# A change to a kernel

A Trainium2 kernel in Tile. Each change is traced through the code before it is run; then its result is given, and at the end why.

## The inputs

From the reference program:

~~~python
D_MODEL = 1024
BATCH = 1
SEQ = 512
DEPTH = 2
EPS = 1e-6
SSD_HEAD_DIM = 64
SSD_INNER = D_MODEL
SSD_HEADS = SSD_INNER // SSD_HEAD_DIM
SSD_GROUPS = 2
SSD_STATE = 128
SSD_CONV = 4
SSD_CHUNK = 128
SSD_XBC = SSD_INNER + 2 * SSD_GROUPS * SSD_STATE
MLA_HEADS = D_MODEL // 128
MLA_NOPE = 128
MLA_ROPE = 64
MLA_V = 128
MLA_Q_LORA = D_MODEL // 2
MLA_KV_LORA = D_MODEL // 4
MLA_QBLOCK = 128
ROPE_THETA = 10000.0
GDN_HEAD_K = 128
GDN_HEAD_V = 128
GDN_V_HEADS = D_MODEL // GDN_HEAD_V
GDN_QK_HEADS = GDN_V_HEADS // 2
GDN_CONV = 4
GDN_CHUNK = 64
GDN_QK = GDN_QK_HEADS * GDN_HEAD_K
GDN_VW = GDN_V_HEADS * GDN_HEAD_V
GDN_QKV = 2 * GDN_QK + GDN_VW
N_BRANCH = 3
D_FF = 4 * D_MODEL
IN_SIZES = (SSD_INNER, SSD_XBC, SSD_HEADS, MLA_Q_LORA, MLA_KV_LORA, MLA_ROPE,
            GDN_QKV, GDN_VW, GDN_V_HEADS, GDN_V_HEADS, N_BRANCH * D_MODEL)
kernel_name = 'hybrid_ssd_mla_gdn_parallel_block'
~~~

The reference program's inputs, by name, type and shape:

~~~text
x: float32 [1, 512, 1024]
positions: int32 [1, 512]
norm1_g: float32 [2, 1024]
w_in: float32 [2, 1024, 9568]
ssd_conv_w: float32 [2, 4, 1536]
ssd_conv_b: float32 [2, 1536]
ssd_dt_bias: float32 [2, 16]
ssd_a_log: float32 [2, 16]
ssd_d: float32 [2, 16]
ssd_norm_g: float32 [2, 1024]
mla_q_norm_g: float32 [2, 512]
mla_w_uq: float32 [2, 512, 1536]
mla_kv_norm_g: float32 [2, 256]
mla_w_ukv: float32 [2, 256, 2048]
gdn_conv_w: float32 [2, 4, 2048]
gdn_dt_bias: float32 [2, 8]
gdn_a_log: float32 [2, 8]
gdn_norm_g: float32 [2, 128]
w_ssd_out: float32 [2, 1024, 1024]
w_mla_out: float32 [2, 1024, 1024]
w_gdn_out: float32 [2, 1024, 1024]
w_out: float32 [2, 1024, 1024]
norm2_g: float32 [2, 1024]
w_up: float32 [2, 1024, 4096]
w_down: float32 [2, 4096, 1024]
final_norm_g: float32 [1024]
~~~

## The kernel

This version passes the check below. Parts that the changes do not touch are left out, as marked.

~~~python
import itertools
from contextlib import ExitStack, contextmanager
import numpy as np
import concourse.bass as bass
import concourse.tile as tile
from concourse import mybir
from concourse._compat import with_exitstack
F32 = mybir.dt.float32
F32R = mybir.dt.float32r
BF16 = mybir.dt.bfloat16
I32 = mybir.dt.int32
AF = mybir.ActivationFunctionType
ALU = mybir.AluOpType
AX = mybir.AxisListType
PSUM = bass.MemoryType.PSUM
DRAM = bass.MemoryType.DRAM
P = 128
S = 512
T = S // P
D = 1024
KD = D // P
EPS = 1e-6
O_SZ, O_XBC, O_DT, O_CQ, O_CKV, O_KR = 0, 1024, 2560, 2576, 3088, 3344
O_GQ, O_GK, O_GV, O_GZ, O_GB, O_GA, O_GATE = 3408, 3920, 4432, 5456, 6480, 6488, 6496
NBLK = 6
HALVES = (slice(0, S // 2), slice(S // 2, S))
PARAMS = ('gdn_conv_w', 'ssd_conv_w', 'ssd_conv_b', 'norm1_g', 'ssd_norm_g', 'mla_q_norm_g', 'mla_kv_norm_g',
          'gdn_norm_g', 'norm2_g')
ROWS = ('ssd_dt_bias', 'gdn_dt_bias', 'ssd_a_log', 'gdn_a_log', 'ssd_d')
# ... lines 30 to 50 left out
def hybrid_kernel(ctx, tc, a, out, depth=2, taps=None):
# ... lines 52 to 54 left out
    def mk(pl, shape, dt, tag, bufs=None):
        return pl.tile(shape, dt, tag=tag, name=f"{tag}_{next(uid)}", bufs=bufs)
    def tap(name, ap):
        if taps and name in taps:
            sync.dma_start(taps[name], ap)
    def f32(ap):
        return ap.bitcast(F32)
    def bc_mid(ap, n):
        sh = list(ap.shape)
        return ap.unsqueeze(1).to_broadcast([sh[0], n] + sh[1:])
    def bc_last(ap, n):
        sh = list(ap.shape)
        return ap.unsqueeze(len(sh)).to_broadcast(sh + [n])
    cst = ctx.enter_context(tc.tile_pool(name="cst", bufs=1))
    sp = ctx.enter_context(tc.tile_pool(name="sp", bufs=1))
    wp = ctx.enter_context(tc.tile_pool(name="wp", bufs=4))
    lp = ctx.enter_context(tc.tile_pool(name="lp", bufs=1))
    ps_acc = ctx.enter_context(tc.tile_pool(name="ps_acc", bufs=4, space=PSUM))
    ps_sm = ctx.enter_context(tc.tile_pool(name="ps_sm", bufs=3, space=PSUM))
    dr = ctx.enter_context(tc.tile_pool(name="dr", bufs=1, space=DRAM))
    def acc_bank():
        return mk(ps_acc, [P, 512], F32, "acc")
    def y_bank():
        return mk(ps_sm, [P, 512], F32, "yt", 1)
    def sm_bank():
        return mk(ps_sm, [P, 512], F32, "sm")
    cm = a["cmats"]
    ct = mk(cst, [P, NBLK * P + 80], F32, "ct")
    def blk(i):
        return ct[:, i * P : (i + 1) * P]
# ... lines 85 to 95 left out
    def load_constants():
        sync.dma_start(ct[:, P : NBLK * P], cm[:, P : NBLK * P])
        sync.dma_start(inv_c, cm[:, (NBLK + 2) * P : (NBLK + 2) * P + 2])
        dve.tensor_copy(id_b, ident)
    def rope_tables(pl):
        am = mk(pl, [P, 2 * P], F32, "qh", 3)
        sync.dma_start(am, cm[:, NBLK * P : (NBLK + 2) * P])
# ... lines 103 to 124 left out
        act.activation(cosT, nn, AF.Sin)
    def split_half(raw, hold=None):
        n = raw.shape[1]
        hi, lo = hold or (mk(wp, [P, n], F32R, "whi"), mk(wp, [P, n], F32R, "wlo"))
        with tc.high_priority():
            act.copy(hi, raw)
            dve.tensor_tensor(lo, raw, f32(hi), ALU.subtract)
        return hi, lo
    def weights(w2d, c0, n, K, hold=None):
        kt = min(1024 // n, K // P)
        step = 512 // n
        for k0 in range(0, K // P, kt):
            raw = mk(wp, [P, kt * n], F32, "wraw", 2)
            sync.dma_start(raw.rearrange("p (k n) -> p k n", n=n),
                           w2d[k0 * P : (k0 + kt) * P, c0 : c0 + n].rearrange("(k p) n -> p k n", p=P))
            for q in range(0, kt, step):
                hi, lo = split_half(raw[:, q * n : (q + step) * n], hold and hold[k0 + q])
                v = lambda x: x.rearrange("p (k n) -> p k n", n=n)
                yield k0 + q, v(hi), v(lo)
    def mm3(o, ah, al, bh, bl, start, stop, more=False):
        pe.matmul(o, ah, bh, start=start, stop=False, skip_group_check=more)
        pe.matmul(o, ah, bl, start=False, stop=False, skip_group_check=more)
        pe.matmul(o, al, bh, start=False, stop=stop, skip_group_check=more)
    def dense_F(gen, cols, K, xh, xl, mid=None, banks=None):
        pss = banks or [acc_bank() for _ in cols]
        last = K // P - 1
        if mid:
            gen = list(gen)
            for i, hf in enumerate(HALVES):
                for ps, c in zip(pss, cols):
                    for k0, wh, wl in gen:
                        for k in range(wh.shape[1]):
                            kk = k0 + k
                            mm3(ps[:, hf], wh[:, k, c], wl[:, k, c], xh[kk][:, hf], xl[kk][:, hf], kk == 0, kk == last)
                if i == 0:
                    mid()
            return pss
        for k0, wh, wl in gen:
            for ps, c in zip(pss, cols):
                for k in range(wh.shape[1]):
                    a_, b_ = wh[:, k, c], wl[:, k, c]
                    mm3(ps[: a_.shape[1], :], a_, b_, xh[k0 + k], xl[k0 + k], k0 + k == 0, k0 + k == last)
        return pss
    def tiles(n):
        return [slice(i, i + P) for i in range(0, n, P)]
    def dense_T(gen, n, K, xh, xl, evac, cols=lambda w: w, mid=None, hook=None):
        pss = [acc_bank()[:, :n] for _ in range(T)]
        last = K // P - 1
        def part(w, ts):
            k0, wh, wl = w
            for t in ts:
                tok = slice(t * P, (t + 1) * P)
                for k in range(wh.shape[1]):
                    kk = k0 + k
                    mm3(pss[t], xh[kk][:, tok], xl[kk][:, tok], cols(wh[:, k, :]), cols(wl[:, k, :]), kk == 0, kk == last)
        if hook:
            gen = list(gen)
            for t in range(T):
                for w in gen:
                    part(w, (t,))
                evac(t, pss[t])
                hook(t)
            return
        if mid:
            lead = [next(gen) for _ in range(4)]
            for w in lead:
                part(w, (0, 1))
            mid()
            for w in lead:
                part(w, (2, 3))
        for w in gen:
            part(w, range(T))
        for t in range(T):
            evac(t, pss[t])
    def split_act(hi, lo, src):
        with tc.high_priority(30):
            act.copy(hi, src)
            dve.tensor_tensor(lo, src, f32(hi), ALU.subtract)
    def split_gain(hi, lo, ps, g):
        act.activation(hi, ps, AF.Copy, scale=g)
        dve.scalar_tensor_tensor(lo, ps, g, f32(hi), ALU.mult, ALU.subtract)
    def rsq(o, ss, scale, eps, exp=None):
        dve.tensor_scalar(o, ss, scale, eps, ALU.mult, ALU.add)
        pool.tensor_tensor(o, o, (exp if exp is not None else nhalf)[:, : o.shape[1]], ALU.pow)
    def silu2(o, x):
        act.activation(o, x, AF.Tanh, scale=0.5)
        dve.scalar_tensor_tensor(o, o, 1.0, x, ALU.add, ALU.mult)
    def hilo_tags(pl, base, n=KD, w=S):
        return ([mk(pl, [P, w], F32R, f"{base}h{k}") for k in range(n)],
                [mk(pl, [P, w], F32R, f"{base}l{k}") for k in range(n)])
    def square(o, x, pl, tag, bufs=2):
        jk = mk(pl, [P, 512], F32, tag, bufs)
        act.activation(jk, x, AF.Square, accum_out=o)
    def row_scale(ss):
        rs = mk(sp, [P, 1], F32, "nrs", 4)
        dve.tensor_tensor(rs, ss[:, 0:1], ss[:, 1:2], ALU.add)
        rsq(rs, rs, 1.0 / D, EPS)
        return rs
    def norm_scale(ts, xs, ssq, pl, tag="xr", bufs=4):
        xr = []
        for t in ts:
            rs = row_scale(ssq[t])
            xr.append(mk(pl, [P, D], F32, tag, bufs))
            dve.tensor_scalar(xr[-1], xs[t], rs, None, ALU.mult)
        return xr
    def norm_turn(ts, xr, gcol, hs, ls):
        n = len(ts)
        tok = slice(ts[0] * P, (ts[-1] + 1) * P)
# ... lines 233 to 245 left out
        yield
    def norm_half(i, xs, ssq, gcol, pl, hs, ls, *tag):
        ts = (2 * i, 2 * i + 1)
        for _ in norm_turn(ts, norm_scale(ts, xs, ssq, pl, *tag), gcol, hs, ls):
            pass
    def load_params(ly):
        pc = mk(sp, [P, 155], F32, "pc", 2)
        prow = mk(sp, [P, 64], F32, "prow", 2)
        if ly == 0:
            act.dma_start(pc, a["pcols"][ly])
        else:
            sync.dma_start(pc, a["pcols"][ly])
            sync.dma_start(prow, a["prows"][ly].partition_broadcast(P))
        return pc, prow
    h_pool = ExitStack()
    hpl = h_pool.enter_context(tc.tile_pool(name="hp", bufs=1, reuse_waits="tile"))
    xpl = hpl
    xt = mk(hpl, [P, T, D], F32, "h")
    xsrc = a["x"][0]
    def in_order(start):
        last = {}
        for i in nc.cur_bb.bb.instructions[start:]:
            if i.engine in last:
                tc.add_manual_dep(i, last[i.engine], mybir.DependencyInfo(mybir.DependencyClass.NoSync, mybir.DependencyReason.DATA),
                                  reason="in_order")
            last[i.engine] = i.name
        return [next(i for i in reversed(nc.cur_bb.bb.instructions) if i.engine == e.engine) for e in (act, dve)]
# ... lines 273 to 276 left out
    def spin(n):
        for i in range(n):
            pe.matmul(ps_warm, warm[:, :P], warm, start=True, stop=True)
    spin(14)
    params = load_params(0)
    xh, xl = hilo_tags(lp, "x")
    first = []
    ssq = [mk(sp, [P, 2], F32, "nss", 4) for t in range(T)]
    def load_x(t):
        for i in range(2):
            hf = slice(i * 512, (i + 1) * 512)
            sync.dma_start(xt[:, t, hf], xsrc[t * P : (t + 1) * P, hf])
    def square_x(t):
        for i in range(2):
            square(ssq[t][:, i : i + 1], xt[:, t, i * 512 : (i + 1) * 512], hpl, "hj")
    def scale_x(*ts):
        return norm_scale(ts, [xt[:, t] for t in range(T)], ssq, hpl)
    def turn_x(xr, *ts):
        return norm_turn(ts, xr, lambda k: params[0][:, 124 + k : 125 + k], xh, xl)
    cq_ps = [acc_bank() for _ in range(T)]
    def first_dense(t, ks):
        tok = slice(t * P, (t + 1) * P)
        for k in ks:
            _, wh, wl = first[k]
            mm3(cq_ps[t], xh[k][:, tok], xl[k][:, tok], wh[:, 0], wl[:, 0], k == 0, k == KD - 1)
    hold = list(zip(*hilo_tags(lp, "y")))
    raws = [mk(hpl, [P, 1024], F32, f"wr{i}") for i in range(4)]
    def load_w(i):
        sync.dma_start(raws[i].rearrange("p (k n) -> p k n", n=512),
                       a["w_in"][0][2 * i * P : (2 * i + 2) * P, O_CQ : O_CQ + 512].rearrange("(k p) n -> p k n", p=P))
    def split_w(i):
        for j in range(2):
            hi, lo = split_half(raws[i][:, j * 512 : (j + 1) * 512], hold[2 * i + j])
            v = lambda x: x.unsqueeze(1)
            first.append((2 * i + j, v(hi), v(lo)))
# ... lines 312 to 321 left out
    xr = scale_x(0)
# ... lines 323 to 333 left out
    xr = scale_x(1)
# ... lines 335 to 345 left out
    xr = scale_x(2, 3)
# ... lines 347 to 357 left out
    for ly in range(depth):
        w_in = a["w_in"][ly]
        pc, prow = params
        gconv = lambda j, c: pc[:, j * 16 + c : j * 16 + c + 1]
        sconv = lambda j, c: pc[:, 64 + j * 12 + c : 64 + j * 12 + c + 1]
        col = lambda i: pc[:, 112 + i : 113 + i]
        sconv_b, g_n1, g_ssd, g_q, g_kv, g_gdn, g_n2 = 0, 12, 20, 28, 32, 34, 35
        @contextmanager
        def behind():
            with ExitStack() as es:
                for i in ends if ly == 0 else ():
                    es.enter_context(tc.issue_after(i))
                yield
        cq_tok = [mk(lp, [P, 512], F32, "mix", 8) for t in range(T)]
        if ly == 0:
            with behind():
                for t in range(T):
                    act.copy(cq_tok[t], cq_ps[t])
            with behind():
                load_constants()
            sync.dma_start(prow, a["prows"][0].partition_broadcast(P))
        else:
            def second_half():
                norm_half(1, [xt[:, t] for t in range(T)], ssq, lambda k: col(g_n1 + k), xpl, xh, xl)
            dense_T(weights(w_in, O_CQ, 512, D), 512, D, xh, xl, lambda t, ps: act.copy(cq_tok[t], ps), mid=second_half)
        h_pool.close()
        mp = ExitStack()
        ml = mp.enter_context(tc.tile_pool(name="ml", bufs=1, reuse_waits="tile"))
        if ly == 0:
            with behind():
                rope_tables(ml)
        sv = mk(ml, [P, T, 32], F32, "sv")
        def step_sizes():
# ... lines 391 to 395 left out
            e0 = act.activation(e1, e1, AF.Exp, scale=-1.0)
            s1 = w24("sps")
            dve.tensor_scalar(s1, e1, 2.0, None, ALU.add)
            dve.reciprocal(s1, s1)
            dve.tensor_tensor(s1, s1, e1, ALU.mult)
            s2 = w24("spq")
            dve.tensor_tensor(s2, s1, s1, ALU.mult)
            dve.tensor_scalar(e1, s2, 1.0 / 15.0, None, ALU.mult)
            for n in (13, 11, 9, 7, 5, 3):
                dve.scalar_tensor_tensor(e1, e1, 1.0 / n, s2, ALU.add, ALU.mult)
            dve.scalar_tensor_tensor(e1, e1, 1.0, s1, ALU.add, ALU.mult)
            dve.tensor_scalar(v, v, 0.0, None, ALU.max)
            spl = w24("spl")
            dve.scalar_tensor_tensor(spl, e1, 2.0, v, ALU.mult, ALU.add)
            aexp = mk(sp, [P, 24], F32, "aexp")
            with tc.issue_after(e0.ins):
                act.activation(aexp, prow[:, 24:48], AF.Exp)
            g24 = mk(sp, [P, T, 24], F32, "g24")
            dve.scalar_tensor_tensor(g24, spl, -1.0, bc_mid(aexp, T), ALU.mult, ALU.mult)
            ps = sm_bank()
            g24f = g24.rearrange("p t n -> p (t n)")
            for i, m in enumerate((incl, gt, ones)):
                pe.matmul(ps[:, i * 96 : (i + 1) * 96], m, g24f, start=True, stop=True)
            dec = mk(sp, [P, 3, T, 24], F32, "dec")
            act.activation(dec.rearrange("p i t n -> p (i t n)"), ps[:, :288], AF.Exp)
# ... lines 421 to 423 left out
            act.activation(beta, sv[:, :, 24:32], AF.Tanh, scale=0.5)
            dve.tensor_scalar(beta, beta, 0.5, 0.5, ALU.mult, ALU.add)
            dtq = mk(sp, [P, T, 16], F32, "dtq")
            q0 = dve.tensor_scalar(dtq, spl[:, :, 0:16], 0.25, None, ALU.mult)
            dsk = mk(sp, [P, 16], F32, "dsk")
            with tc.issue_after(q0.ins):
                dve.tensor_scalar(dsk, prow[:, 48:64], 0.25, None, ALU.mult)
            tap("spl", spl)
            tap("dec", dec)
            tap("beta", beta)
            return dec, ndec, beta, dtq, dsk, g24
        def cum_rows(pl):
            g4 = mk(pl, [P, T, 4, 32], F32, "wk0")
            pool.memset(g4.rearrange("p t a n -> p (t a n)"), 0.0)
            g2 = g24.unsqueeze(2).to_broadcast([P, T, 2, 24])
            dve.tensor_copy(g4[:, :, 0:2, 0:24], g2)
            dve.tensor_scalar(g4[:, :, 2:4, 0:24], g2, -1.0, None, ALU.mult)
            ps = sm_bank()
            for t in range(T):
                pe.matmul(ps[:, t * P : (t + 1) * P], g4[:, t].rearrange("p a n -> p (a n)"), incl, start=True, stop=True)
            hi = mk(pl, [P, S], F32R, "wk1")
            act.copy(hi, ps)
            lo = mk(pl, [P, S], F32R, "wk2")
            dve.tensor_tensor(lo, ps, f32(hi), ALU.subtract)
            W = mk(pl, [P, T, P], F32R, "cw")
            M = mk(pl, [P, T, 4, P], F32R, "cm")
            dve.tensor_copy(W[:64].rearrange("p t m -> p (t m)"), ones[:64, 0:1].to_broadcast([64, S]))
            i4 = ind.unsqueeze(2).to_broadcast([P, 4, P])
            for q, x in ((0, hi), (32, lo)):
                act.copy(W[64 + q : 96 + q].rearrange("p t m -> p (t m)"), f32(x[64 + q : 96 + q]))
                for t in range(T):
                    dve.tensor_tensor(M[q : q + 32, t], bc_mid(f32(x[q : q + 32, t * P : (t + 1) * P]), 4), i4[q : q + 32], ALU.mult)
            for t in range(T):
                act.copy(M[64:, t], i4[64:])
            return W, M
        cum = []
        def seg_exp(pl, o, t, h0):
            w = mk(pl, [P, P], F32R, "sg", 2)
            dve.tensor_scalar(w, f32(cum[0][:, t]), sel[:, h0 // 4 : h0 // 4 + 1], None, ALU.mult)
            ps = sm_bank()
            pe.matmul(ps, w, cum[1][:, t].rearrange("p i l -> p (i l)"), start=True, stop=True)
            of = o.rearrange("p i l -> p (i l)")
            act.activation(of, ps, AF.Relu, scale=-1.0)
            act.activation(of, of, AF.Exp, scale=-1.0)
        mixed = [None] * KD
        def out_proj(w2d, br, yh, yl, pl, part=range(4)):
            for dp in part:
                tg = []
                for ps in dense_F(weights(w_in, O_GATE + br * D + dp * 256, 256, D), tiles(256), D, xh, xl):
                    t_ = mk(pl, [P, S], F32, "cva", 2)
                    act.activation(t_, ps, AF.Tanh, scale=0.5)
                    tg.append(t_)
                for j, ps in enumerate(dense_F(weights(w2d, dp * 256, 256, D), tiles(256), D, yh, yl)):
                    d = 2 * dp + j
                    if mixed[d] is None:
                        mixed[d] = mk(lp, [P, S], F32, "mix", 8)
                        dve.scalar_tensor_tensor(mixed[d], tg[j], 1.0, ps, ALU.add, ALU.mult)
                    else:
                        dve.scalar_tensor_tensor(tg[j], tg[j], 1.0, ps, ALU.add, ALU.mult)
                        dve.tensor_tensor(mixed[d], mixed[d], tg[j], ALU.add)
        def latent(tok, width, gi, nm):
            nk = width // P
            ss = mk(sp, [P, T], F32, "lss")
            for t in range(T):
                jk = mk(ml, [P, width], F32, "pn3", 2)
                act.activation(jk, tok[t], AF.Square, accum_out=ss[:, t : t + 1])
            rs = mk(sp, [P, T], F32, "lrs")
            rsq(rs, ss, 1.0 / width, EPS)
            for t in range(T):
                dve.tensor_scalar(tok[t], tok[t], rs[:, t : t + 1], None, ALU.mult)
            hs, ls = hilo_tags(ml, nm, nk)
            for k in range(nk):
                ps = sm_bank()
                for t in range(T):
                    pe.transpose(ps[:, t * P : (t + 1) * P], tok[t][:, k * P : (k + 1) * P], ident)
                split_gain(hs[k], ls[k], ps, col(gi + k))
            return hs, ls
        ck_tok = [mk(lp, [P, 256], F32, "mix", 8) for t in range(T)]
        kr = mk(ml, [P, T, 2, 64], F32, "qp")
        def ck_out(t, ps):
            act.copy(ck_tok[t], ps[:, :256])
            dve.tensor_copy(kr[:, t], bc_mid(ps[:, 256:320], 2))
            dve.tensor_copy(sv[:, t], ps[:, 320:352])
        with behind():
            dense_T(weights(a["w_ck"][ly], 0, 352, D), 352, D, xh, xl, ck_out)
        cqh, cql = latent(cq_tok, 512, g_q, "cq")
        ckh, ckl = latent(ck_tok, 256, g_kv, "ck")
        def rope(src):
            sw_ = mk(lp, [P, S], F32, "mix", 8)
            for i in range(4):
                act.dma_start(sw_[32 * i : 32 * i + 32], src[32 * (i ^ 1) : 32 * (i ^ 1) + 32])
            ta = mk(lp, [P, S], F32, "mix", 8)
            dve.tensor_tensor(ta, src, cosT, ALU.mult)
            dve.tensor_tensor(sw_, sw_, sinT, ALU.mult)
            dve.tensor_tensor(ta, ta, sw_, ALU.add)
            return ta
        kd = mk(lp, [P, S], F32, "mix", 8)
        ps = sm_bank()
        for t in range(T):
            pe.transpose(ps[:, t * P : (t + 1) * P], kr[:, t].rearrange("p i n -> p (i n)"), ident)
        act.copy(kd, ps)
        kpe = rope(kd)
        kph = mk(ml, [P, S], F32R, "kph")
        kps = mk(ml, [P, S], F32R, "kps")
        act.copy(kph, kpe)
        act.copy(kps[:64], kpe[:64])
        dve.tensor_tensor(kps[64:], kpe[64:], f32(kph[64:]), ALU.subtract)
        pts = [mk(ml, [P, S], F32R, f"pt{i}") for i in range(2)]
        for x in pts:
# ... lines 533 to 536 left out
        scale = (128 + 64) ** -0.5
        yh, yl = hilo_tags(lp, "y")
        for hp in range(4):
            def q_weights():
                for k0 in (0, 2):
                    raw = mk(wp, [P, 768], F32, "wraw", 2)
                    sync.dma_start(raw.rearrange("p (k n) -> p k n", k=2),
                                   a["mla_w_uq"][ly][k0 * P : (k0 + 2) * P, hp * 384 : (hp + 1) * 384].rearrange("(k p) n -> p k n", p=P))
                    for k in range(2):
                        rv = raw[:, k * 384 : (k + 1) * 384].rearrange("p (h n) -> p h n", h=2)
                        hi = mk(wp, [P, 384], F32R, "whi")
                        lo = mk(wp, [P, 384], F32R, "wlo")
# ... lines 549 to 551 left out
                        act.copy(pv(hi), rv[:, :, P:])
                        dve.tensor_tensor(nv(lo), rv[:, :, :P], f32(nv(hi)), ALU.subtract)
                        dve.tensor_tensor(pv(lo), rv[:, :, P:], f32(pv(hi)), ALU.subtract)
                        yield k0 + k, hi.unsqueeze(1), lo.unsqueeze(1)
            *pq, pp = dense_F(q_weights(), tiles(384), 512, cqh, cql)
            def head_tiles(pss, nm, c=None):
                res = []
                for ps in pss:
                    hi = mk(ml, [P, S], F32R, nm + "h", 3)
                    lo = mk(ml, [P, S], F32R, nm + "l", 3)
                    if c is None:
                        split_act(hi, lo, ps)
                    else:
                        act.mul(hi, ps, c)
                        dve.scalar_tensor_tensor(lo, ps, c, f32(hi), ALU.mult, ALU.subtract)
                    res.append((hi, lo))
                return res
            qs = head_tiles(pq, "q", scale)
            qp = mk(ml, [P, S], F32, "qp")
            act.mul(qp, pp, scale)
            qr = rope(qp)
            qd = mk(lp, [P, S], F32, "mix", 8)
            for i in range(2):
                act.dma_start(qd[64 * i : 64 * i + 64], qr[64 * (1 - i) : 64 * (1 - i) + 64])
            qps = [mk(ml, [P, S], F32R, f"qps{j}") for j in range(2)]
            for j in range(2):
                half, other = (slice(64 * i, 64 * i + 64) for i in (j, 1 - j))
                act.copy(qps[j][half], qr[half])
                dve.tensor_tensor(qpl[j][half], qr[half], f32(qps[j][half]), ALU.subtract)
                act.copy(qps[j][other], qd[other])
            wkv = list(weights(a["mla_w_ukv"][ly], hp * 512, 512, 256))
            with tc.high_priority(30):
                ks = head_tiles(dense_F(wkv, [slice(0, P), slice(256, 256 + P)], 256, ckh, ckl), "k")
            vs = [[mk(ml, [P, T, P], F32R, nm, 2) for nm in ("vh", "vl")] for _ in range(2)]
            def ev(t, ps):
                for j in range(2):
                    split_act(*(x[:, t, :] for x in vs[j]), ps[:, j * P : (j + 1) * P])
            dense_T(wkv, 256, 256, ckh, ckl, ev, lambda w: w.rearrange("p (h n) -> p h n", h=2)[:, :, P:])
            for j in range(2):
                qh, ql = qs[j]
                kh, kl = ks[j]
                pn = []
                for t in range(T):
                    n = max(256, (t + 1) * P)
                    tok = slice(t * P, (t + 1) * P)
                    ps = sm_bank()
                    o = ps[:, :n]
                    pe.matmul(o, qh[:, tok], kh[:, :n], start=True, stop=False)
                    pe.matmul(o, qh[:, tok], kl[:, :n], start=False, stop=False)
                    pe.matmul(o, ql[:, tok], kh[:, :n], start=False, stop=False)
                    pe.matmul(o, qps[j][:, tok], kps[:, :n], start=False, stop=False)
                    pe.matmul(o, qpl[j][:, tok], kph[:, :n], start=False, stop=False)
# ... lines 604 to 643 left out
        y_mla = (yh, yl)
        def conv_silu(pl, ps, taps_, bias, o):
            acc = mk(pl, [P, S], F32, "cva", 2)
            with tc.high_priority():
                if bias is None:
                    act.activation(acc, ps, AF.Copy, scale=taps_[3])
                else:
                    act.activation(acc, ps, AF.Identity, scale=taps_[3], bias=bias)
                for d in (1, 2, 3):
                    dve.scalar_tensor_tensor(acc[:, d:], ps[:, : S - d], taps_[3 - d], acc[:, d:], ALU.mult, ALU.add)
                silu2(o, acc)
        def silu_T(pl, c0, o):
            dense_T(weights(w_in, c0, 512, D), 512, D, xh, xl, lambda t, ps: silu2(o[:, t, :], ps))
        bp = ExitStack()
        br = bp.enter_context(tc.tile_pool(name="br", bufs=1, reuse_waits="tile"))
        def ssd_group(g, yh, yl):
            h0 = 8 * g
            xs = mk(br, [P, T, 512], F32, "tok", 5)
# ... lines 662 to 665 left out
            def conv(ps, c, o):
                conv_silu(br, ps, [sconv(j, c) for j in range(4)], col(sconv_b + c), o)
# ... lines 668 to 740 left out
        def gconv_silu(ps, c, o):
            conv_silu(br, ps, [gconv(j, c) for j in range(4)], None, o)
        def key_tiles(c0):
            res = [mk(br, [P, S], F32, "ft", 6) for _ in range(2)]
            for i, ps in enumerate(dense_F(weights(w_in, O_GQ + c0 * P, 256, D), tiles(256), D, xh, xl)):
                gconv_silu(ps, c0 + i, res[i])
            return res
# ... lines 748 to 810 left out
        def gdn_inverses(nts, xs):
            N = [nt.rearrange("p t h n -> p (t h) n") for nt in nts]
            EV = [slice(64 * p_, 64 * p_ + 32) for p_ in range(2)]
            OD = [slice(64 * p_ + 32, 64 * p_ + 64) for p_ in range(2)]
# ... lines 815 to 849 left out
        def gdn_unit(u, kT, ork, cc, cd, Yt, yh, yl):
# ... lines 851 to 853 left out
            for i in range(2):
                sq = mk(br, [P, S], F32, "ft4", 2)
                act.activation(sq, qT[i], AF.Square)
                for t in range(T):
                    pe.matmul(pss[:, i * T + t : i * T + t + 1], sq[:, t * P : (t + 1) * P], ones[:, 0:1], start=True, stop=True)
            ssq = mk(sp, [P, 2, T], F32, "gss", 2)
            dve.tensor_scalar(ssq.rearrange("p i t -> p (i t)"), pss[:, :8], 4.0 * EPS, None, ALU.add)
            rq = mk(sp, [P, 2, T], F32, "grq", 2)
            pool.tensor_tensor(rq.rearrange("p i t -> p (i t)"), ssq.rearrange("p i t -> p (i t)"), nhalf[:, :8], ALU.pow)
            ktok = [mk(br, [P, T, P], F32, "kt", 2) for i in range(2)]
            for i in range(2):
# ... lines 865 to 870 left out
            for i in range(2):
                for j, pj in enumerate(dense_F(weights(w_in, O_GV + (4 * u + 2 * i) * P, 256, D), tiles(256), D, xh, xl)):
                    h = 2 * i + j
                    vf = mk(br, [P, S], F32, "ft4", 2)
# ... lines 875 to 884 left out
            for t in range(T):
                tok = slice(t * P, (t + 1) * P)
                Y = Yt[:, t]
                e = mk(br, [P, 4, P], F32, "eE", 2)
                seg_exp(br, e, t, hd0)
                pg = sm_bank()
                for i in range(2):
                    pe.matmul(pg[:, i * P : (i + 1) * P], kT[i][:, tok], qT[i][:, tok], start=True, stop=True)
                gk = mk(br, [P, 2, P], F32, "gk", 2)
                dve.tensor_tensor(gk, hv(pg)[:, 0:2], bc_mid(incl, 2), ALU.mult)
# ... lines 895 to 897 left out
                if t > 0:
                    pk = sm_bank()
                    for i in range(2):
                        pe.matmul(pk[:, i * 256 : (i + 1) * 256], kT[i][:, tok], st[:, i * 256 : (i + 1) * 256], start=True, stop=True)
                    for h in range(4):
                        dve.scalar_tensor_tensor(hv(r)[:, h], hv(pk)[:, h], ndec[:, t, 4 * u + h : 4 * u + h + 1], hv(r)[:, h], ALU.mult, ALU.add)
                pw = sm_bank()
                for h in range(4):
                    pe.matmul(pw[:, h * P : (h + 1) * P], Y[:, h, :], r[:, h * P : (h + 1) * P], start=True, stop=True)
                vn = mk(br, [P, 512], F32, "wk1")
                dve.tensor_tensor(hv(vn), hv(pw), bc_last(cc[:, t, :], P), ALU.mult)
                sn = None
                if t < T - 1:
# ... lines 911 to 914 left out
                    for i in range(2):
                        pe.matmul(pS[:, i * 256 : (i + 1) * 256], ktok[i][:, t, :], vd[:, i * 256 : (i + 1) * 256], start=True, stop=True)
                    sn = mk(br, [P, 512], F32, "st", 2)
                    if t == 0:
                        act.copy(sn, pS)
                    else:
                        for h in range(4):
                            dve.scalar_tensor_tensor(hv(sn)[:, h], hv(st)[:, h], hdec(2, t, h), hv(pS)[:, h], ALU.mult, ALU.add)
                po = sm_bank()
                for h in range(4):
                    pe.matmul(po[:, h * P : (h + 1) * P], pt_[:, h, :], vn[:, h * P : (h + 1) * P], start=True, stop=True)
                o = mk(br, [P, 512], F32, "wk3")
                if t > 0:
                    pq = sm_bank()
                    for i in range(2):
                        pe.matmul(pq[:, i * 256 : (i + 1) * 256], qT[i][:, tok], st[:, i * 256 : (i + 1) * 256], start=True, stop=True)
                    act.copy(o, po)
                    for h in range(4):
                        dve.scalar_tensor_tensor(hv(o)[:, h], hv(pq)[:, h], hdec(0, t, h), hv(o)[:, h], ALU.mult, ALU.add)
                else:
                    act.copy(o, po)
                st = sn
                for h in range(4):
                    jk = mk(br, [P, P], F32, "gk", 2)
                    act.activation(jk, o[:, h * P : (h + 1) * P], AF.Square, accum_out=ss[:, t, h : h + 1])
                rqt = mk(sp, [P, 4], F32, "grt", 2)
                for j in range(2):
                    dve.tensor_scalar(rqt.rearrange("p (i j) -> p i j", j=2)[:, :, j], rq[:, :, t], 128.0 ** -0.5, None, ALU.mult)
                ms = mk(sp, [P, 4], F32, "gms", 2)
                dve.tensor_tensor(ms, ss[:, t, :], rqt, ALU.mult)
                dve.tensor_tensor(ms, ms, rqt, ALU.mult)
                rsq(ms, ms, 1.0 / 128, EPS)
                dve.scalar_tensor_tensor(ms, ms, 0.5, rqt, ALU.mult, ALU.mult)
                for h in range(4):
                    gzh = hv(gz[:, t, :])[:, h]
                    dve.scalar_tensor_tensor(gzh, gzh, ms[:, h : h + 1], hv(o)[:, h], ALU.mult, ALU.mult)
            for c in range(4):
                k = 4 * u + c
                ps = y_bank()
                for t in range(T):
                    pe.transpose(ps[:, t * P : (t + 1) * P], gz[:, t, c * P : (c + 1) * P], ident)
                split_gain(yh[k], yl[k], ps, col(g_gdn))
                tap(f"ygdn{k}", f32(yh[k]))
        cum[:] = cum_rows(br)
        d_n, d_x, d_y = (mk(dr, [2, 16, 4, 32, 32], F32, n, 2) for n in ("d_n", "d_x", "d_y"))
        mats = [gdn_matrix(u) for u in range(2)]
        nts = [m[4] for m in mats]
        blocks = gdn_blocks(nts)
        ys = hilo_tags(lp, "y")
        ssd_group(0, *ys)
        gdn_inverses(nts, blocks)
        out_proj(a["w_mla_out"][ly], 1, *y_mla, br, (0, 1))
        ssd_group(1, *ys)
        out_proj(a["w_mla_out"][ly], 1, *y_mla, br, (2, 3))
        out_proj(a["w_ssd_out"][ly], 0, *ys, br)
        yg = hilo_tags(lp, "y")
        for u in range(2):
            gdn_unit(u, *mats[u], *yg)
        out_proj(a["w_gdn_out"][ly], 2, *yg, br)
        bp.close()
        h_pool = ExitStack()
        hpl = h_pool.enter_context(tc.tile_pool(name="hp", bufs=1, reuse_waits="tile"))
        h = mk(hpl, [P, T, D], F32, "h")
        for t in range(T):
            sync.dma_start(h[:, t, :], xsrc[t * P : (t + 1) * P, :])
        mh, mlo = hilo_tags(lp, "y")
        for d in range(KD):
            split_act(mh[d], mlo[d], mixed[d])
        last = ly == depth - 1
        hts = [h[:, t] for t in range(T)]
        ssq = [mk(sp, [P, 2], F32, "nss", 4) for _ in range(T)]
        xh, xl = hilo_tags(lp, "x")
        n2 = lambda i, pl, *tag: norm_half(i, hts, ssq, lambda k: col(g_n2 + k), pl, xh, xl, *tag)
        with tc.tile_pool(name="wo", bufs=1, reuse_waits="tile") as wo:
            for c in range(2):
                def ev(t, ps):
                    hs_ = h[:, t, c * 512 : (c + 1) * 512]
                    dve.scalar_tensor_tensor(hs_, ps, 0.5, hs_, ALU.mult, ALU.add)
                    square(ssq[t][:, c : c + 1], hs_, wo, "hj")
                hold = list(zip(*hilo_tags(wo, "w"))) if c == 1 else None
                hook = (lambda t: t == 2 and n2(0, wo, "xr", 2)) if c == 1 else None
                dense_T(weights(a["w_out"][ly], c * 512, 512, D, hold), 512, D, mh, mlo, ev, hook=hook)
        h_ssq = [mk(sp, [P, 2], F32, "nss", 4) for _ in range(T)]
        if not last:
            params = load_params(ly + 1)
            hd = mk(dr, [S, D], F32, "hd")
        def finish(t):
            sync.dma_start(hd[t * P : (t + 1) * P, :], h[:, t, :])
        with tc.tile_pool(name="ff", bufs=1, reuse_waits="tile") as fp:
            fk = lambda x: x.rearrange("p (k n) -> p k n", k=2)
            def up(qd, after):
                (yh, yl), mx = hilo_tags(lp, "y"), [mk(lp, [P, S], F32R, "mix", 8) for _ in range(8)]
                fx = [mk(fp, [P, S], F32R, f"fx{i}") for i in range(4)]
                ops = {}
                for i, n in enumerate(("a11", "a12", "a22", "s1")):
                    ops[n] = [(yh[2 * i + e], yl[2 * i + e]) for e in range(2)]
                ops["s2"], ops["s3"] = ([(mx[4 * i + 2 * e], mx[4 * i + 2 * e + 1]) for e in range(2)] for i in range(2))
                ops["s4"] = [(fx[2 * e], fx[2 * e + 1]) for e in range(2)]
                def put(n, e, src):
                    split_act(*(fk(x) for x in ops[n][e]), src)
                def comb(n, e, x, y, op):
                    s = fk(mk(fp, [P, S], F32, "fs", 3))
                    dve.tensor_tensor(s, x, y, op)
                    put(n, e, s)
                    return s
                fs = []
                for c in range(4):
                    f = mk(fp, [P, 2 * S], F32, "f", 4)
                    mid = (lambda: n2(1, fp, "f", 4)) if qd == c == 0 else None
                    banks = None
                    if qd > 0 and c < 2:
                        banks = [sm_bank(), sm_bank() if c else y_bank()]
                    for j, ps in enumerate(dense_F(weights(a["w_up"][ly], qd * 1024 + c * 256, 256, D), tiles(256), D, xh, xl, mid, banks)):
                        act.activation(f[:, j * S : (j + 1) * S], ps, AF.Relu)
                    act.activation(f, f, AF.Square)
                    t0, t1 = (fk(f)[:, :, hf] for hf in HALVES)
                    fs.append((t0, t1))
                    if c < 2:
                        put("a11", c, t0)
                        comb("s3", c, t0, t1, ALU.subtract)
                    else:
                        e = c - 2
                        put("a12", e, t0)
                        s = comb("s1", e, fs[e][1], t1, ALU.subtract)
                        s = comb("s2", e, s, fs[e][0], ALU.subtract)
                        def rest(e=e, t0=t0, t1=t1, s=s):
                            comb("s4", e, t0, s, ALU.add)
                            put("a22", e, t1)
                        if e == 0:
                            rest()
                    after(c)
                return ops, rest
            def down_weights(qd):
                b = {}
                def plus(o, x, y):
                    for q in (slice(0, 1024), slice(1024, 2048)):
                        dve.tensor_tensor(o[:, q], x[:, q], y[:, q], ALU.add)
                def after(c):
                    i, j = ((0, 0), (0, 1), (1, 1), (1, 0))[c]
                    b[i, j] = mk(fp, [P, 4 * 512], F32, f"wr{i}{j}")
                    rows, cols = (slice(o + 512 * e, o + 512 * (e + 1)) for o, e in ((qd * D, i), (0, j)))
                    sync.dma_start(b[i, j].rearrange("p (k n) -> p k n", k=4), a["w_down"][ly][rows, cols].rearrange("(k p) n -> p k n", p=P))
                    if c == 2:
                        b["p1"] = mk(fp, [P, 4 * 512], F32, "wp1")
                        plus(b["p1"], b[0, 0], b[0, 1])
                    if c == 3:
                        plus(b[0, 1], b[0, 1], b[1, 1])
                return b, after
            def down(qd, ops, b, rest):
                x, z = ([acc_bank() for _ in range(2)] for _ in range(2))
                def product(ps, n, raw, start, i, j, op, done):
                    w = []
                    for k in range(4):
                        w.append(split_half(raw(k)))
                        if done == 2 and qd == 3:
                            continue
                        for t in range(2):
                            mul(ps, n, w, k, t, start)
                    for t in range(2):
                        if done == 2 and qd == 3:
                            for k in range(4):
                                mul(ps, n, w, k, t, start)
                        r = 2 * i + t
                        hs_ = h[:, r, j * 512 : (j + 1) * 512]
                        dve.tensor_tensor(hs_, hs_, ps[t], op)
                        if done and qd == 3:
                            square(h_ssq[r][:, j : j + 1], hs_, fp, "fs", 3)
                            if done == 2:
                                finish(r)
                def mul(ps, n, w, k, t, start):
                    ah, al = (o[:, k % 2 * 256 + t * P : k % 2 * 256 + (t + 1) * P] for o in ops[n][k // 2])
                    mm3(ps[t], ah, al, *w[k], start and k == 0, k == 3, not start)
                b11, p3, b21, b22, p1 = (b[n] for n in ((0, 0), (0, 1), (1, 0), (1, 1), "p1"))
                halves = [mk(fp, [P, 2 * S], F32, "f", 4) for _ in range(2)]
                for q, o in enumerate(halves):
                    cs = slice(q * 1024, (q + 1) * 1024)
                    dve.tensor_tensor(o, p1[:, cs], b22[:, cs], ALU.add)
                gb = None
                if last and qd == 3:
                    gb = mk(fp, [P, D], F32, "f", 4)
                    sync.dma_start(gb, a["final_norm_g"].partition_broadcast(P))
                p2 = lambda k: halves[k // 2][:, k % 2 * 512 : k % 2 * 512 + 512]
                of = lambda o: lambda k: o[:, k * 512 : (k + 1) * 512]
                product(x, "a11", of(b11), True, 0, 0, ALU.add, 0)
                rest()
                product(z, "s1", of(p1), True, 1, 1, ALU.add, 0)
                p4 = b11
                for q, o in enumerate(halves):
                    cs = slice(q * 1024, (q + 1) * 1024)
                    dve.tensor_tensor(p4[:, cs], o, b21[:, cs], ALU.add)
                product(x, "s2", p2, False, 0, 1, ALU.subtract, 0)
                product([sm_bank() for _ in range(2)], "a12", of(b21), True, 0, 0, ALU.add, 1)
                product(x, "s3", of(p3), False, 1, 1, ALU.subtract, 1)
                product(z, "s4", of(b22), False, 0, 1, ALU.add, 1)
                if qd == 3:
                    if not last:
                        for t in range(2):
                            finish(t)
                        norm_half(0, hts, h_ssq, lambda k: params[0][:, 124 + k : 125 + k], fp, *nx, "f", 4)
                if qd == 3 and last:
                    last_product(x, ops["a22"], of(p4), gb)
                else:
                    product(x, "a22", of(p4), False, 1, 0, ALU.add, 2)
            def last_product(ps, op, raw, gb):
                NS = mybir.DependencyInfo(mybir.DependencyClass.NoSync, mybir.DependencyReason.DATA)
# ... lines 1120 to 1123 left out
                one = lambda: mk(sp, [P, 1], F32, "nrs", 4)
                def store(r, c, eng=sync):
                    eng.dma_start(out[0][rows(r), c], hr(r, c))
                def add_square(t, c, ss):
                    hs_, n = hr(2 + t, c), c.stop - c.start
                    dve.tensor_tensor(hs_, hs_, ps[t][:, c], ALU.add)
                    jk = mk(fp, [P, S], F32, "fs", 3)
                    if n == 256:
                        dve.scalar_tensor_tensor(jk[:, :n], hs_, 1.0, hs_, ALU.mult, ALU.mult, accum_out=ss)
                    else:
                        act.activation(jk[:, :n], hs_, AF.Square, accum_out=ss)
# ... lines 1135 to 1140 left out
                A, B = slice(0, 256), slice(256, 512)
# ... lines 1142 to 1170 left out
                for i in nc.cur_bb.bb.instructions[start:]:
                    if i.engine in prev:
                        tc.add_manual_dep(i, prev[i.engine], NS, reason="in_order")
# ... lines 1174 to 1180 left out
        if not last:
            xpl = h_pool.enter_context(tc.tile_pool(name="xp", bufs=1, reuse_waits="tile"))
# ... lines 1183 to 1185 left out
_INS = ['x', 'positions', 'w_in', 'mla_w_uq', 'mla_w_ukv', 'w_ssd_out', 'w_mla_out', 'w_gdn_out', 'w_out', 'w_up',
        'w_down', 'final_norm_g']
def lay_out(inputs):
    v = {n: np.asarray(x) for n, x in inputs.items()}
    res = {n: np.ascontiguousarray(v[n]) for n in _INS}
    depth = v["w_in"].shape[0]
    cols = np.concatenate([v[n].reshape(depth, -1, P) for n in PARAMS], axis=1)
    res["pcols"] = np.ascontiguousarray(cols.transpose(0, 2, 1))
    res["prows"] = np.concatenate([v[n] for n in ROWS], axis=1)
    res["w_ck"] = np.concatenate([v["w_in"][:, :, c : c + n] for c, n in ((O_CKV, 256), (O_KR, 64), (O_DT, 16), (O_GA, 8), (O_GB, 8))], axis=2)
    res["cmats"] = shape_constants()
    return res
def kernel(**inputs):
# ... lines 1199 to 1202 left out
    for name, v in lay_out(inputs).items():
        arrays[f"in_{name}_dram"] = v
        args[name] = nc.dram_tensor(f"in_{name}_dram", v.shape, mybir.dt.from_np(v.dtype), kind="ExternalInput").ap()
    out = nc.dram_tensor("out_0_dram", (1, S, D), F32, kind="ExternalOutput").ap()
# ... lines 1207 to 1211 left out
~~~

## The check

Each version is built for the chip and then run in the instruction-level simulator with its race detector on. The run must end, and the outputs must be finite and agree with the reference within bounds. A version can fail by a data race, a semaphore race, a deadlock, NaN or inf, wrong values, a read of memory that it has not written, or a refusal by the build. The simulator fills memory that was never written with NaN and refuses most reads of bytes that still belong to an earlier tile. Tile gives a tile its slot at its first write; tiles of one tag take their slots in the order in which the code first writes them, while other ready work may be reordered; a deadlock over slots is found when the kernel is built.

## Change 1, to the kernel above

~~~diff
--- before.py
+++ after.py
@@ -466,7 +466,7 @@
             act.activation(of, ps, AF.Relu, scale=-1.0)
             act.activation(of, of, AF.Exp, scale=-1.0)
         mixed = [None] * KD
-        def out_proj(w2d, br, yh, yl, pl, part=range(4)):
+        def out_proj(w2d, br, yh, yl, pl, part=range(4), after=lambda dp: None):
             for dp in part:
                 tg = []
                 for ps in dense_F(weights(w_in, O_GATE + br * D + dp * 256, 256, D), tiles(256), D, xh, xl):
@@ -481,6 +481,7 @@
                     else:
                         dve.scalar_tensor_tensor(tg[j], tg[j], 1.0, ps, ALU.add, ALU.mult)
                         dve.tensor_tensor(mixed[d], mixed[d], tg[j], ALU.add)
+                after(dp)
         def latent(tok, width, gi, nm):
             nk = width // P
             ss = mk(sp, [P, T], F32, "lss")
@@ -970,30 +971,103 @@
         yg = hilo_tags(lp, "y")
         for u in range(2):
             gdn_unit(u, *mats[u], *yg)
-        out_proj(a["w_gdn_out"][ly], 2, *yg, br)
         bp.close()
         h_pool = ExitStack()
         hpl = h_pool.enter_context(tc.tile_pool(name="hp", bufs=1, reuse_waits="tile"))
         h = mk(hpl, [P, T, D], F32, "h")
-        for t in range(T):
-            sync.dma_start(h[:, t, :], xsrc[t * P : (t + 1) * P, :])
-        mh, mlo = hilo_tags(lp, "y")
-        for d in range(KD):
-            split_act(mh[d], mlo[d], mixed[d])
         last = ly == depth - 1
         hts = [h[:, t] for t in range(T)]
         ssq = [mk(sp, [P, 2], F32, "nss", 4) for _ in range(T)]
-        xh, xl = hilo_tags(lp, "x")
-        n2 = lambda i, pl, *tag: norm_half(i, hts, ssq, lambda k: col(g_n2 + k), pl, xh, xl, *tag)
         with tc.tile_pool(name="wo", bufs=1, reuse_waits="tile") as wo:
-            for c in range(2):
-                def ev(t, ps):
-                    hs_ = h[:, t, c * 512 : (c + 1) * 512]
-                    dve.scalar_tensor_tensor(hs_, ps, 0.5, hs_, ALU.mult, ALU.add)
-                    square(ssq[t][:, c : c + 1], hs_, wo, "hj")
-                hold = list(zip(*hilo_tags(wo, "w"))) if c == 1 else None
-                hook = (lambda t: t == 2 and n2(0, wo, "xr", 2)) if c == 1 else None
-                dense_T(weights(a["w_out"][ly], c * 512, 512, D, hold), 512, D, mh, mlo, ev, hook=hook)
+            pair = lambda n: [tuple(mk(wo, [P, S], F32R, f"{n}{e}{i}") for i in range(2)) for e in range(2)]
+            ops = {"a11": pair("o")}
+            raws = {}
+            def raw_block(i, j):
+                raws[i, j] = mk(wo, [P, 4 * 512], F32, f"wr{i}{j}")
+                sync.dma_start(raws[i, j].rearrange("p (k n) -> p k n", k=4),
+                               a["w_out"][ly][i * 512 : (i + 1) * 512, j * 512 : (j + 1) * 512].rearrange("(k p) n -> p k n", p=P))
+            def sums(o, x, y):
+                for q in (slice(0, 1024), slice(1024, 2048)):
+                    dve.tensor_tensor(o[:, q], x[:, q], y[:, q], ALU.add)
+            def put(n, d, src):
+                j = d % 2 * 256
+                split_act(*(x[:, j : j + 256] for x in ops[n][d // 2 % 2]), src)
+            def comb(n, d, x, y, op):
+                f = mk(wo, [P, 256], F32, "fd", 4)
+                dve.tensor_tensor(f, x, y, op)
+                put(n, d, f)
+                return f
+            part = lambda d, i: mixed[d][:, HALVES[i]]
+            later = []
+            def after(dp):
+                raw_block(*((0, 0), (0, 1), (1, 1), (1, 0))[dp])
+                if dp == 0:
+                    for t in range(T):
+                        sync.dma_start(h[:, t, :], xsrc[t * P : (t + 1) * P, :])
+                if dp == 1:
+                    ops["s3"], ops["s1"] = pair("p"), pair("q")
+                if dp == 2:
+                    raws["p1"] = mk(wo, [P, 4 * 512], F32, "wp1")
+                    sums(raws["p1"], raws[0, 0], raws[0, 1])
+                if dp == 3:
+                    sums(raws[0, 1], raws[0, 1], raws[1, 1])
+                if dp == 1:
+                    for d in range(4):
+                        put("a11", d, part(d, 0))
+                        comb("s3", d, part(d, 0), part(d, 1), ALU.subtract)
+            out_proj(a["w_gdn_out"][ly], 2, *yg, wo, after=after)
+            yq = list(zip(*hilo_tags(lp, "y")))
+            ops["s2"], ops["a12"], ops["s4"], ops["a22"] = ([yq[2 * i], yq[2 * i + 1]] for i in range(4))
+            for d in range(4, 8):
+                with tc.high_priority():
+                    f = comb("s1", d, part(d - 4, 1), part(d, 1), ALU.subtract)
+                    f = comb("s2", d, f, part(d - 4, 0), ALU.subtract)
+                    later.append((d, f))
+            xh, xl = hilo_tags(lp, "x")
+            n2 = lambda i, pl, *tag: norm_half(i, hts, ssq, lambda k: col(g_n2 + k), pl, xh, xl, *tag)
+            x, z = ([acc_bank() for _ in range(2)] for _ in range(2))
+            def product(ps, n, raw, start, i, j, sign, done):
+                w = []
+                for k in range(4):
+                    w.append(split_half(raw(k)))
+                    if done < 2:
+                        for t in range(2):
+                            mul(ps, n, w, k, t, start)
+                for t in range(2):
+                    if done == 2:
+                        for k in range(4):
+                            mul(ps, n, w, k, t, start)
+                    r = 2 * i + t
+                    hs_ = h[:, r, j * 512 : (j + 1) * 512]
+                    dve.scalar_tensor_tensor(hs_, ps[t], 0.5 * sign, hs_, ALU.mult, ALU.add)
+                    if done:
+                        square(ssq[r][:, j : j + 1], hs_, wo, "cva", 2)
+            def mul(ps, n, w, k, t, start):
+                ah, al = (o[:, k % 2 * 256 + t * P : k % 2 * 256 + (t + 1) * P] for o in ops[n][k // 2])
+                mm3(ps[t], ah, al, *w[k], start and k == 0, k == 3, not start)
+            halves = [mk(wo, [P, D], F32, "xr", 2) for _ in range(2)]
+            b22 = raws[1, 1]
+            for q, o in enumerate(halves):
+                cs = slice(q * 1024, (q + 1) * 1024)
+                dve.tensor_tensor(o, raws["p1"][:, cs], b22[:, cs], ALU.add)
+            of = lambda o: lambda k: o[:, k * 512 : (k + 1) * 512]
+            p2 = lambda k: halves[k // 2][:, k % 2 * 512 : k % 2 * 512 + 512]
+            product(x, "a11", of(raws[0, 0]), True, 0, 0, 1, 0)
+            product(z, "s1", of(raws["p1"]), True, 1, 1, 1, 0)
+            for d, f in later:
+                put("a12", d, part(d, 0))
+                comb("s4", d, part(d, 0), f, ALU.add)
+                put("a22", d, part(d, 1))
+            p4 = raws[0, 0]
+            for q, o in enumerate(halves):
+                cs = slice(q * 1024, (q + 1) * 1024)
+                dve.tensor_tensor(p4[:, cs], o, raws[1, 0][:, cs], ALU.add)
+            product(x, "s2", p2, False, 0, 1, -1, 0)
+            product([sm_bank() for _ in range(2)], "a12", of(raws[1, 0]), True, 0, 0, 1, 1)
+            product(x, "s3", of(raws[0, 1]), False, 1, 1, -1, 1)
+            product(z, "s4", of(b22), False, 0, 1, 1, 1)
+            n2(0, wo, "xr", 2)
+            product(x, "a22", of(p4), False, 1, 0, 1, 2)
         h_ssq = [mk(sp, [P, 2], F32, "nss", 4) for _ in range(T)]
         if not last:
             params = load_params(ly + 1)
~~~

### Trace

1. The diff, hunk by hunk.
- Hunks 1 and 2: `out_proj` gains `after`, called once per `dp`; the default does nothing.
- Hunk 3: the GDN `out_proj` moves behind `bp.close()` into pool `wo`. The two `dense_T` calls on `w_out` become seven block products. New `wo` tags: `o`, `p`, `q` pairs, `wr00`..`wr11`, `wp1`, `fd` (4 slots), `cva` (2); `xr` (2) was in `wo` before. Reused: `y`, `x`, `mix` in `lp`; `nss`; `whi`, `wlo`; PSUM `acc` (4), `sm` (3).

2. Does `out_proj` still read anything of pool `br`? Its parameter `br` is the integer 2, and `pl` is now `wo`. Its operands `xh`, `xl`, `yg`, `mixed` live in `lp`. The new `xh, xl = hilo_tags(lp, "x")` comes after the call, so the call sees the old tiles. `bp.close()` removes nothing it needs.

3. Is `mixed` final when read? `after(1)` reads `mixed[0..3]`, whose GDN terms were added at `dp` 0 and 1. The loop `for d in range(4, 8)` follows `dp` = 3. Both reads come after the last write.

4. Weight blocks. `after` loads B11 = (0,0), B12 = (0,1), B22 = (1,1), B21 = (1,0). At `dp` = 2, `p1` = B11+B12, both loaded. At `dp` = 3, `raws[0, 1]` becomes p3 = B12+B22, after `p1` read it. `halves` = p2 = p1+B22. `p4` = p2+B21 overwrites `raws[0, 0]` after the `a11` product split it.

5. Activation indices. `put` writes columns `d % 2 * 256` of `ops[n][d // 2 % 2]`: d = 4 gives pair 0, column 0; d = 5 pair 0, column 256; d = 7 pair 1, column 256. `mul` reads `ops[n][k // 2]` at `k % 2 * 256 + t * P`, so k = d − 4 matches. With A11, A21 = `part(0..3, 0/1)` and A12, A22 = `part(4..7, 0/1)`: s3 = A11−A21, s1 = A21−A22, s2 = s1−A11, s4 = A12+s2.

6. The sums. x = A11B11 goes to C11, later plus A12B21: complete. z = s1·p1 goes to C22. x2 = x + s2·p2 expands to A11B11 + (A21−A22)(B11+B12+B22) − A11(B11+B12+B22).
- x3 = x2 + (A11−A21)(B12+B22) = A21B11 − A22·p2. C22 = z − x3 = A21B12 + A22B22.
- x4 = x3 + A22(p2+B21) = A21B11 + A22B21 = C21.
- z2 = z + s4·B22; C12 = z2 − x2 = A12B22 + A11B12.
Every term carries 0.5 through `0.5 * sign`. The algebra is right.

7. Continued accumulation. `x[0]`, `x[1]`, `z[0]`, `z[1]` are four whole banks, equal to `bufs=4`. `start and k == 0` sets the first flag once per bank; later products add with `start=False`. The Trainium skill, "PSUM — Partial Sum Buffer", states that bits stay set until the next first matmul over that bank, and that a synchronised read of a partial sum is allowed. VectorE only reads these banks. Two `sm` banks fit in three slots.

8. Tag `fd`, four slots. `comb` makes `f = mk(wo, [P, 256], F32, "fd", 4)`. In `after(1)` four s3 tiles are each read only by their own `put`, so they free. Does the s1/s2 loop fit? Let Fa(d) be the s1 tile and Fb(d) the s2 tile. Fa(d) frees after `put("s1")` and the s2 subtraction. Fb(d) is kept by `later.append((d, f))` until `comb("s4", d, part(d, 0), f, ALU.add)`.
- d = 4: Fa, Fb take two slots; Fa frees. Held: 1.
- d = 5: two of the three free slots; held: 2.
- d = 6: both free slots; held: 3.
- d = 7: Fa(7) takes the last slot. Fb(7) is written by `dve.tensor_tensor(f, x, y, op)` with `x` = Fa(7), so it needs a fifth slot while Fa(7) is still being read.

9. Can a slot free by reordering? Fa(7) frees only after the write of Fb(7), which reads it. Fb(4), Fb(5), Fb(6) free only after their s4 `comb`. That `comb` is one instruction reading Fb(d) and first-writing a new `fd` tile G(d). Tiles of one tag are first written in code order, so G(4) follows Fb(7). Fb(7) waits for a slot, the slot of Fb(4) waits for G(4), and G(4) waits for Fb(7). Even ahead of Fb(7), G(4) would find all four slots taken once Fa(7) is placed. `tc.high_priority()` changes priority, not the slot count. The passing `up` survives with three `fs` slots because `rest()` runs at once for e = 0 and keeps a single tile over; here three are kept while two more are needed. The cycle holds on every schedule, already in layer 0.

10. Tags `y` and `x`. `yq` takes the single slots after the last GDN matmul reads `yg`; the new `xh` is first written in `n2` after the last gate matmul. Neither release depends on later work. `norm_turn` is partly left out, and its PSUM use is not judged.

11. Tags `cva` and `xr`. Two `tg` tiles per `dp` fit two slots, and the junk tiles of `square` follow them in code order. `halves` are last read by the `p4` sums and the s2 splits, before `n2(0, wo, "xr", 2)` takes both slots. With `done == 2`, four `split_half` pairs are held against `bufs=4` of `wp`: exactly enough.

12. `ssq` writers. Rows 0, 1: column 0 at `a12`, column 1 at `s4`, both ahead of `n2(0)`. Rows 2, 3: column 1 at `s3`, column 0 at `a22`, each after the last update of that block of `h`. `h` is loaded at `dp` = 0.

13. Space. `wo` per partition: pairs 12 × 2 = 24 KiB, raws 32, `wp1` 8, `fd` 4, `cva` 4, `xr` 8: 80 KiB. The later pool `ff` holds 8 + 6 + 16 + 32 + 8 = 70 KiB beside the same `h`. Printed long-lived tags: `x` 32, `y` 32, `mix` 16, `whi`/`wlo` 16, `wraw` 8, `ct` 3.3, `h` 16: about 123 KiB, giving about 203 KiB against roughly 208 usable where the DMA scratch is the default 16 KiB. `sp` and the remaining constants are partly left out, so the total cannot be closed in bytes; a refusal for space remains possible.

14. Weighing. Values, PSUM flags and first reads check out. The `fd` cycle of steps 8 and 9 is certain from printed lines and should be found when the kernel is built. A space refusal is only possible and ranks below it. The forecast is a deadlock over slots.

Verdict before the run: it deadlocks (chance of passing: 3 in 100).

### Result

The version deadlocked.

~~~text
DeadlockException: Deadlock detected!
Tile wraw_1889_8416 (needed by I-8417, InstDMACopy from kernel.py::138) is waiting for a slot of tag 'wraw' of pool 'wp' (bufs=2); all of that tag's slots are held by wraw_1866_8238, wraw_1871_8248.
Tile fd_1727_7772 (needed by I-7773, InstTensorTensor from kernel.py::997) is waiting for a slot of tag 'fd' of pool 'wo' (bufs=4); all of that tag's slots are held by fd_1721_7748, fd_1723_7756, fd_1725_7764, fd_1726_7768.
Tile whi_1796_8038 (needed by I-8040, InstTensorCopy from kernel.py::130) is waiting for a slot of tag 'whi' of pool 'wp' (bufs=4); all of that tag's slots are held by whi_1776_7948, whi_1790_8008, whi_1792_8018, whi_1794_8028.
If the tiles on a line above must be live at the same time, raise bufs= for their tag or give some of them another tag.
  line 1281, in kernel: with tile.TileContext(nc) as tc:
~~~

## Trying a fix

Steps 8 and 9 found this cycle: `fd_1721`, `fd_1723`, `fd_1725` are Fb(4) to Fb(6), `fd_1726` is Fa(7), and `fd_1727` is Fb(7). The `wraw` and `whi` lines follow from it. Four slots suffice only if s1 and s4 leave `fd`.

~~~diff
--- before.py
+++ after.py
@@ -993,6 +993,6 @@
                 j = d % 2 * 256
                 split_act(*(x[:, j : j + 256] for x in ops[n][d // 2 % 2]), src)
-            def comb(n, d, x, y, op):
-                f = mk(wo, [P, 256], F32, "fd", 4)
+            def comb(n, d, x, y, op, *tag):
+                f = mk(wo, [P, 256], F32, *(tag or ("fd", 4)))
                 dve.tensor_tensor(f, x, y, op)
                 put(n, d, f)
@@ -1021,5 +1021,5 @@
             for d in range(4, 8):
                 with tc.high_priority():
-                    f = comb("s1", d, part(d - 4, 1), part(d, 1), ALU.subtract)
+                    f = comb("s1", d, part(d - 4, 1), part(d, 1), ALU.subtract, "cva", 2)
                     f = comb("s2", d, f, part(d - 4, 0), ALU.subtract)
                     later.append((d, f))
@@ -1057,5 +1057,5 @@
             for d, f in later:
                 put("a12", d, part(d, 0))
-                comb("s4", d, part(d, 0), f, ALU.add)
+                comb("s4", d, part(d, 0), f, ALU.add, "cva", 2)
                 put("a22", d, part(d, 1))
             p4 = raws[0, 0]
~~~

`fd` now holds the four kept s2 tiles and nothing beside them. The s1 and s4 tiles take turns in the two `cva` slots, after the last `tg` tiles and before the junk of `square`, and none of them waits for a later tile of that tag. No byte is added. What remains is the space total of step 13 and a fault in left-out lines that the deadlock hid. Chance of passing: 82 in 100.

The patched version passed the check.

The pass confirms that the patched version builds with four `fd` and two `cva` slots, that the `whi` and `wraw` waits went with the `fd` cycle, and that space suffices; it was not run on a chip. The patch cures the fault and keeps the change, but the s1 and s4 tiles now share two slots with the `square` junk. "Four slots suffice only if" is false: writing s2 over s1 and s4 over s2 would also fit. "Nothing beside them" leaves out the earlier s3 tiles.

## Why change 1 failed

The check's rule decides the case: tiles of one tag are first written in code order, so a kept tile whose last reader itself first-writes a later tile of that tag frees only if that later tile, and every tile of the tag before it in code order, can get another slot. Before the change there was no `fd` tag. The model for these lines, `up`, makes only two such trips, and `if e == 0: rest()` consumes the first kept tile at once, so its s1, s2 and s4 tiles need at most two of the three `fs` slots together.

On a chip. The build stops while the instructions are being ordered, so no program exists and nothing reaches a chip.

The trace in hindsight. The forecast was right, and steps 8 and 9 decided it. One reason in step 9 does not hold by count: `up` makes only two such trips, so even with both s2 tiles kept the peak would be one kept tile and two more, which is three, and three `fs` slots would hold them without the early `rest()`. The forecast does not rest on that remark.

The space doubt of step 13 is settled: the patched version builds, and the patch leaves `wo` at the 80 KiB counted there. Its pass also bears out, in the simulator only, the algebra of step 6, the continued accumulation of step 7 and the `whi` fit of step 11. Steps 10 and 13 touched left-out lines and said so. The message does not name the layer claimed in step 9.

To carry over. When a change keeps tiles of a rotating tag in a list for a later loop, count the peak: kept tiles plus the input and output, where they are of that tag, of the instruction that first-writes the next one. Check whether the kept tiles' last reader itself needs a new slot of that tag.
